# A change to a kernel

A Trainium2 kernel in Tile for eight cores. Each change is traced through the code before it is run; then its result is given, and at the end why.

## The inputs

From the reference program:

~~~python
D_MODEL = 1024
BATCH = 1
SEQ = 2048
DEPTH = 1
CHUNK = 64
A_HEADS = 4
A_HEAD_DIM = 64
A_WIDTH = A_HEADS * A_HEAD_DIM
SGU_BLOCK = 128
B_WIDTH = 256
CONV_WIDTH = 31
C_HEADS = 8
C_HEAD_DIM = 64
C_WIDTH = C_HEADS * C_HEAD_DIM
DECAY_LORA = 64
ICLR_LORA = 64
MIX_WIDTH = A_WIDTH + B_WIDTH + C_WIDTH
PLE_DIM = 256
C_SHIFT_COLS = 3 * C_WIDTH + DECAY_LORA + ICLR_LORA
IN_COLS = 3 * A_WIDTH + 3 * B_WIDTH + C_SHIFT_COLS + C_WIDTH
RMS_EPS = 1e-6
LN_EPS = 1e-5
GN_EPS = 64e-5
DECAY_SCALE = math.exp(-0.5)
kernel_name = "hybrid_sgu_conformer_rwkv7_stream"
_drawn_inputs = setup_float32
def setup_float32(seed: int = 0) -> dict:
    key = jax.random.key(0)
    ks = jax.random.split(key, 40)
    f32 = jnp.float32
    def nrm(k, shape, scale):
        return jax.random.normal(k, shape, f32) * scale
    def gain(k, shape):
        return 1.0 + 0.05 * jax.random.normal(k, shape, f32)
    L = DEPTH
    return {
        'x': nrm(ks[0], (BATCH, SEQ, D_MODEL), 1.0),
        'p': nrm(ks[1], (DEPTH, BATCH, SEQ, PLE_DIM), 1.0),
        'pre_norm_g': gain(ks[2], (L, D_MODEL)),
        'w_in': nrm(ks[3], (L, D_MODEL, IN_COLS), D_MODEL ** -0.5),
        'sgu_ln_g': gain(ks[4], (L, A_WIDTH)),
        'sgu_ln_b': nrm(ks[5], (L, A_WIDTH), 0.01),
        'sgu_w': nrm(ks[6], (L, A_HEADS, SGU_BLOCK, SGU_BLOCK), SGU_BLOCK ** -0.5),
        'sgu_b': 1.0 + nrm(ks[7], (L, A_HEADS, SGU_BLOCK), 0.1),
        'conv_w': nrm(ks[8], (L, CONV_WIDTH, B_WIDTH), CONV_WIDTH ** -0.5),
        'conv_b': nrm(ks[9], (L, B_WIDTH), 0.01),
        'conv_ln_g': gain(ks[10], (L, B_WIDTH)),
        'conv_ln_b': nrm(ks[11], (L, B_WIDTH), 0.01),
        'pw_w': nrm(ks[12], (L, B_WIDTH, B_WIDTH), B_WIDTH ** -0.5),
        'pw_b': nrm(ks[13], (L, B_WIDTH), 0.01),
        'shift_mu': jax.random.uniform(ks[14], (L, C_SHIFT_COLS), f32),
        'w0': nrm(ks[15], (L, C_WIDTH), 0.5),
        'w_up': nrm(ks[16], (L, DECAY_LORA, C_WIDTH), 0.5 * DECAY_LORA ** -0.5),
        'a0': nrm(ks[17], (L, C_WIDTH), 0.5),
        'a_up': nrm(ks[18], (L, ICLR_LORA, C_WIDTH), 0.5 * ICLR_LORA ** -0.5),
        'k_k': 0.85 + nrm(ks[19], (L, C_WIDTH), 0.05),
        'k_a': gain(ks[20], (L, C_WIDTH)),
        'r_k': nrm(ks[21], (L, C_HEADS, C_HEAD_DIM), 0.1),
        'lnx_g': gain(ks[22], (L, C_WIDTH)),
        'lnx_b': nrm(ks[23], (L, C_WIDTH), 0.01),
        'w_out': nrm(ks[24], (L, MIX_WIDTH, D_MODEL), MIX_WIDTH ** -0.5),
        'post_norm_g': gain(ks[25], (L, D_MODEL)),
        'ple_w': nrm(ks[26], (L, PLE_DIM, D_MODEL), PLE_DIM ** -0.5),
        'ple_gate_w': nrm(ks[27], (L, D_MODEL, D_MODEL), D_MODEL ** -0.5),
        'ple_gate_b': nrm(ks[28], (L, D_MODEL), 0.01),
    }
def setup_float32(seed=0):
    import zlib
    import numpy as np
    out = dict(_drawn_inputs(seed))
    spreads = {}
    factors = {'sgu_ln_g': 4.287,
     'sgu_ln_b': 46.773,
     'conv_b': 8.0,
     'conv_ln_g': 4.609,
     'conv_ln_b': 59.558,
     'pw_b': 40.9,
     'k_k': 64.0,
     'lnx_b': 30.131,
     'ple_gate_b': 43.271,
     'sgu_b': 4.385,
     'w_up': 4.712,
     'k_a': 5.031,
     'lnx_g': 6.005}
    for name, (base, spread) in spreads.items():
        noise = np.random.default_rng([zlib.crc32(name.encode()), seed]).standard_normal(out[name].shape)
        drawn = base * np.exp(spread * noise) if base else spread * noise
        out[name] = __import__('jax').numpy.asarray(drawn.astype(out[name].dtype))
    for name, factor in factors.items():
        out[name] = (out[name] * factor).astype(out[name].dtype)
    return out
def setup_inputs():
    return {k: jnp.asarray(v).astype(jnp.bfloat16) for k, v in setup_float32(0).items()}
~~~

## The kernel

This version passes the check below. Parts that the changes do not touch are left out, as marked.

~~~python
import itertools
import math
import numpy as np
import ml_dtypes
from concourse import mybir, bass
from concourse.libnrt import get_dma_mask_from_physical, logical_to_physical_core_id, PhysicalAddress
BF = mybir.dt.bfloat16
F32 = mybir.dt.float32
I32 = mybir.dt.int32
A = mybir.ActivationFunctionType
OP = mybir.AluOpType
DS = math.exp(-0.5)
def input_shard_spec():
    return {}
def consts():
# ... lines 16 to 34 left out
    t2 = np.arange(128)[None, :]
    c[:, 960:1088] = blk * (p[:, None] <= t2)
    c[:, 1088:1216] = p[:, None] // 4 == t2 // 4
# ... lines 38 to 40 left out
def kernel(tc, ins, outs):
    nc = tc.nc
    V, S, G, PE, SY = nc.vector, nc.scalar, nc.gpsimd, nc.tensor, nc.sync
    out = outs[0]
    pid = nc.partition_id()
    RG = [list(range(8))]
    cst_d = nc.inline_tensor(consts(), name="cst_tab")
# ... lines 48 to 50 left out
    with tc.sbuf_pool(name="sb", bufs=1) as sb, tc.sbuf_pool(name="wk", bufs=2) as wk, \
            tc.sbuf_pool(name="big", bufs=1) as big, \
            tc.psum_pool(name="ps", bufs=4) as pp:
        def T(shape, dt, name):
            return sb.tile(shape, dt, name=name)
        def bank(dt=F32, tag="b"):
            n = 512 if dt == F32 else 1024
            return pp.tile([128, n], dt, name=tag)
        def fbank(dt=F32):
            return bank(dt, "f")
# ... lines 61 to 64 left out
        S.activation(warm[:, 4:8], warm[:, 0:4], A.Tanh)
# ... lines 66 to 73 left out
        gateb = T([128, 1024], BF, "gateb")
        for v_ in (vrA, vrB, vrC, w0r, sgub, convb, gateb, wupW, wupA):
            V.memset(v_[:], 0.0)
        xt = T([128, 2, 1024], BF, "xt")
        front_cm = tc.sbuf_pool(name="front", bufs=1)
        front = front_cm.__enter__()
        xh = front.tile([128, 256], BF, name="xh")
        x2 = ins["x"][0]
        mk = T([128, 1], F32, "mk")
        SY.dma_start(out=xh[:], in_=x2[bass.ds((pid * 256 + 2016) % 2048, 32), :].rearrange("t (q c) -> (t q) c", q=4))
        for tt in range(2):
# ... lines 85 to 91 stand in the diff
        rows = {}
        pos = {0: 0, 1: 0, 2: 0}
        def vec(which, q, name, ap, n):
            rows[name] = (which, pos[which])
            vr = (vrA, vrB, vrC)[which]
            q.dma_start(out=vr[pos[which]:pos[which] + n, :], in_=ap)
            pos[which] += n
        def r1(name):
            return ins[name][0].rearrange("(t p) -> t p", p=128)
        vec(0, S, "png", r1("pre_norm_g"), 8)
        vec(0, S, "mu", r1("shift_mu"), 13)
        vec(0, G, "kk", r1("k_k"), 4)
        vec(0, G, "a0", r1("a0"), 4)
        vec(0, G, "ka", r1("k_a"), 4)
        vec(1, G, "cw", ins["conv_w"][0].rearrange("w (t p) -> (w t) p", p=128), 62)
        vec(2, G, "rk", ins["r_k"][0].rearrange("(t h) d -> t (h d)", h=2), 4)
        vec(2, G, "lg", r1("lnx_g"), 4)
        vec(2, G, "lb", r1("lnx_b"), 4)
        vec(2, G, "pwb", r1("pw_b"), 2)
        vec(2, G, "clg", r1("conv_ln_g"), 2)
        vec(2, G, "clb", r1("conv_ln_b"), 2)
        win = ins["w_in"][0].rearrange("(k p) c -> p k c", p=128)
        def wload(name, c0, n, off):
            t = big.tile([128, 8, n], BF, name=name, offset=off * 1024)
# ... lines 116 to 121 stand in the diff
        SY.dma_start(out=w0r[0:1, :], in_=ins["w0"][:, :])
        wr = wload("wr", 1536, 512, 10)
        wv = wload("wv", 2560, 512, 18)
        wB = wload("wB", 768, 768, 26)
        sgw = T([128, 4, 128], BF, "sgw")
        SY.dma_start(out=sgw[:], in_=ins["sgu_w"][0].rearrange("h i j -> i h j"))
        SY.dma_start(out=sgub[0:1, :], in_=ins["sgu_b"][:, :, :].rearrange("o h i -> o (h i)"))
        SY.dma_start(out=convb[0:1, :], in_=ins["conv_b"][:, :])
        lgB = T([128, 256], BF, "lgB")
        SY.dma_start(out=lgB[:], in_=ins["sgu_ln_g"][0].partition_broadcast(128))
        lbB = T([128, 256], BF, "lbB")
        SY.dma_start(out=lbB[:], in_=ins["sgu_ln_b"][0].partition_broadcast(128))
# ... lines 134 to 136 left out
        SY.dma_start(out=pww[:], in_=ins["pw_w"][0].rearrange("(k p) c -> p k c", p=128))
        pt = T([128, 2, 256], BF, "pt")
        SY.dma_start(out=pt[:], in_=ins["p"][0, 0][bass.ds(pid * 256, 256), :].rearrange("(t p) c -> p t c", p=128))
        wple = T([128, 2, 1024], BF, "wple")
        SY.dma_start(out=wple[:], in_=ins["ple_w"][0].rearrange("(k p) c -> p k c", p=128))
        SY.dma_start(out=gateb[0:1, :], in_=ins["ple_gate_b"][:, :])
        pgB = T([128, 1024], BF, "pgB")
        SY.dma_start(out=pgB[:], in_=ins["post_norm_g"][0].partition_broadcast(128))
        mhalf = T([128, 8], F32, "mhalf")
        V.memset(mhalf[:], -0.5)
        def rsqrt_pool(y, u, n):
            G.tensor_tensor(y, u, mhalf[0:u.shape[0], 0:n], OP.pow)
        def rsqrt(u, shape, name):
            sh = list(shape)
            ti = wk.tile(sh, I32, name=name + "_i")
            y = wk.tile(sh, F32, name=name + "_y")
            a = wk.tile(sh, F32, name=name + "_a")
            full = tuple(slice(None) for _ in sh)
            V.tensor_scalar(ti[full], u.bitcast(I32), 1, None, OP.logical_shift_right)
            V.tensor_scalar(y[full].bitcast(I32), ti[full], -1.0, 1597463007.0, OP.mult, OP.add)
            for _ in range(2):
                V.tensor_tensor(a[full], y[full], y[full], OP.mult)
                V.scalar_tensor_tensor(a[full], a[full], -0.5, u, OP.mult, OP.mult)
                V.scalar_tensor_tensor(y[full], a[full], 1.5, y[full], OP.add, OP.mult)
            return y
        class Fill:
# ... lines 163 to 166 left out
            def add(self, *g):
                self.q.append(itertools.chain(*g))
            def go(self, n=1.0):
                ready = list(self.q)
# ... lines 171 to 194 left out
        pvt = bank(BF)
        PE.transpose(pvt[:, 0:128], vrA[:], idn)
        V.tensor_copy(vtA[:], pvt[:, 0:128])
        def col(name, i=0):
            w, c = rows[name]
            return (vtA, vtB, vtC)[w][:, c + i:c + i + 1]
# ... lines 201 to 206 left out
        def derive(name, src, n, m, a):
            doff[name] = dpos[0]
            V.tensor_scalar(dv[:, dpos[0]:dpos[0] + n], colr(src, n), m, a, OP.mult, OP.add)
            dpos[0] += n
        def dcol(name, i=0):
            return dv[:, doff[name] + i:doff[name] + i + 1]
# ... lines 213 to 217 left out
        blk4 = front.tile([128, 128], F32, name="blk4")
        V.tensor_copy(blk4[:], cs_[:, 1088:1216])
        junk = front.tile([128, 1024], BF, name="junk")
        junk2 = front.tile([128, 1024], BF, name="junk2")
        S.activation(junk[:, 0:256], xh[:], A.Square, accum_out=ss[:, 2:3])
        V.scalar_tensor_tensor(junk2[:], xt[:, 0, :], 1.0, xt[:, 0, :], OP.mult, OP.mult, accum_out=ss[:, 0:1])
        S.activation(junk[:], xt[:, 1, :], A.Square, accum_out=ss[:, 1:2])
        pv1 = bank(BF)
        PE.transpose(pv1[:, 0:128], vrB[:], idn)
        V.tensor_copy(vtB[:], pv1[:, 0:128])
        pss = bank()
# ... lines 229 to 235 stand in the diff
        V.tensor_scalar(ms[:, 0:2], ss[:, 0:2], 1.0 / 1024, 1e-6, OP.mult, OP.add)
        rsqrt_pool(rs[:], ms[:], 3)
        cwb = T([128, 62], BF, "cwb")
        BD = T([128, 4, 4, 128], BF, "BD")
        Hs = T([128, 4, 4, 128], BF, "Hs")
# ... lines 241 to 263 stand in the diff
            V.tensor_tensor(hTh[:, :, j], phv[:, :, j],
# ... lines 265 to 273 stand in the diff
        def shifted(dst, wt, c0, mi):
            ps = bank()
            zT(ps[:, 0:257], wt, c0, 31, 257)
            tmp = wk.tile([128, 256], BF, name="shtmp")
            S.activation(tmp[:], ps[:, 0:256], A.Identity, scale=col("mu", mi))
            V.scalar_tensor_tensor(dst, ps[:, 1:257], dcol("omu", mi), tmp[:], OP.mult, OP.add)
        def shifted_ag(dst, wt, c0, mi):
            ps = bank()
            zT(ps[:, 0:257], wt, c0, 31, 257)
            tmp = wk.tile([128, 256], BF, name="shtmp")
            tmq = wk.tile([128, 256], BF, name="shtmq")
            S.activation(tmp[:], ps[:, 0:256], A.Identity, scale=col("mu", mi))
            S.activation(tmq[:], ps[:, 1:257], A.Identity, scale=dcol("omu", mi))
            G.tensor_tensor(dst, tmp[:], tmq[:], OP.add)
        def H(h):
            return slice(h * 64, h * 64 + 64)
# ... lines 290 to 295 left out
        G1 = T([128, 4, 256], BF, "G1")
        G2 = T([128, 4, 256], BF, "G2")
# ... lines 298 to 303 left out
        def g_vecs():
            pv2 = fbank(BF)
            PE.transpose(pv2[:, 0:128], vrC[:], idn)
            V.tensor_copy(vtC[:], pv2[:, 0:128])
            derive("lbh", "lb", 4, 0.5, 0.0)
            derive("clgh", "clg", 2, 0.5, 0.0)
            derive("clbh", "clb", 2, 0.5, 0.0)
            for ct in range(4):
                G.tensor_scalar(rkm[:, ct, :], cs_[:, 512:640], col("rk", ct), 0.5, OP.mult, OP.mult)
        def diag_pool():
            for w in range(31):
                G.tensor_scalar(diag[:, 0, w, :], idn, col("cw", w * 2), 0.5, OP.mult, OP.mult)
        def diag_dve(w0, w1):
            V.tensor_tensor(diag[:, 1, w0:w1, :], idn.unsqueeze(1).to_broadcast([128, w1 - w0, 128]),
                            cwb[:].rearrange("p (w t) -> p t w", t=2)[:, 1, w0:w1].unsqueeze(2).to_broadcast([128, w1 - w0, 128]), OP.mult)
        def ln_tok(dsts, srcs):
            n = len(srcs)
            mv = wk.tile([128, 2, 2], F32, name="bmv")
            for i, src in enumerate(srcs):
# ... lines 323 to 326 left out
            V.tensor_scalar(ve[:, 0:n], mv[:, 0:n, 1], 1e-5, None, OP.add)
            rr = wk.tile([128, 2], F32, name="brr")
            rsqrt_pool(rr[:, 0:n], ve[:, 0:n], n)
            for i, (dst, src) in enumerate(zip(dsts, srcs)):
                V.tensor_scalar(dst, src, mv[:, i, 0:1], rr[:, i:i + 1], OP.subtract, OP.mult)
        sgb = T([128, 512], BF, "sgb")
        def g_Bz():
            for ct in range(2):
                pv_, pg_ = fbank(), fbank()
# ... lines 336 to 339 left out
                th = wk.tile([128, 286], BF, name="th286")
                S.activation(th[:], pg_[:, 0:286], A.Tanh, scale=0.5)
                V.scalar_tensor_tensor(y2[:, ct, :], th[:], 1.0, pv_[:, 0:286], OP.add, OP.mult)
            pgb = fbank()
# ... lines 344 to 346 left out
            th = wk.tile([128, 512], BF, name="th512")
            S.activation(th[:], pgb[:], A.Tanh, scale=0.5)
            V.scalar_tensor_tensor(sgb[:], th[:], 1.0, pgb[:], OP.add, OP.mult)
        def g_conv():
            for tt in range(2):
                pc = fbank()
                PE.matmul(pc[:, 0:256], lhsT=E0, rhs=convb[:], start=True, stop=False)
# ... lines 354 to 359 left out
                ln_tok([cn[:, tt, :]], [pc[:, 0:256]])
            yield WAIT
            pb = fbank(BF)
            pcn = pb[:, 0:512].rearrange("p (a t) -> p a t", a=2)
            for ct in range(2):
                for tt in range(2):
                    PE.transpose(pcn[:, ct, tt * 128:(tt + 1) * 128], cn[:, tt, ct * 128:(ct + 1) * 128], idn)
            yield 0.3
            for ct in range(2):
# ... lines 369 to 375 stand in the diff
            for co in range(2):
                for ci in range(2):
                    PE.matmul(ppw[:, co * 256:(co + 1) * 256], lhsT=pww[:, ci, co * 128:(co + 1) * 128], rhs=s2[:, ci, :],
                              start=(ci == 0), stop=(ci == 1))
            yield WAIT
            for ct in range(2):
                tb = wk.tile([128, 256], BF, name="tb256")
                S.activation(tb[:], ppw[:, ct * 256:(ct + 1) * 256], A.Identity, scale=0.5, bias=col("pwb", ct))
                V.scalar_tensor_tensor(OUT[:, 2 + ct, :], tb[:], 0.5, sgb[:, ct * 256:(ct + 1) * 256], OP.mult, OP.mult)
        def g_A():
            pvs = [fbank() for _ in range(2)]
            for tt in range(2):
                for k in range(8):
                    PE.matmul(pvs[tt][:, 0:256], lhsT=hT[:, k, 32 + tt * 128:160 + tt * 128], rhs=wA[:, k, 256:512],
# ... lines 390 to 393 left out
            for tt in range(2):
                G.tensor_tensor(vn[:, tt, :], vn[:, tt, :], lgB[:], OP.mult)
                G.tensor_tensor(vn[:, tt, :], vn[:, tt, :], lbB[:], OP.add)
            pb = fbank(BF)
            for h in range(4):
                PE.transpose(pb[:, h * 128:(h + 1) * 128], sgw[:, h, :], idn)
            S.activation(WT[:], pb[:, 0:512].rearrange("p (a t) -> p a t", a=4), A.Copy)
            V.memset(WT[64:128, :, 0:64], 0.0)
            yield WAIT
            pu, pga = fbank(), fbank()
# ... lines 404 to 406 left out
            th = wk.tile([128, 512], BF, name="th512")
            S.activation(th[:], pga[:], A.Tanh, scale=0.5)
            sga = wk.tile([128, 512], BF, name="sg512")
            V.scalar_tensor_tensor(sga[:], th[:], 1.0, pga[:], OP.add, OP.mult)
# ... lines 411 to 415 left out
            pmx = fbank()
            for h in range(4):
                o = pmx[H(h % 2), (h // 2) * 256:(h // 2) * 256 + 256]
                PE.matmul(o, lhsT=E0[:, 0:64], rhs=sgub[:, h * 128:(h + 1) * 128].unsqueeze(1).to_broadcast([128, 2, 128]), start=True, stop=False)
# ... lines 420 to 424 left out
        def g_done(name):
            done.append(name)
            yield 0.01
        def g_gc():
            for g2 in range(2):
                pz, pbn = fbank(), fbank()
                for j in range(2):
                    ct = g2 * 2 + j
                    zT(pz[:, j * 256:(j + 1) * 256], wg, ct * 128, 32, 256)
                    PE.matmul(pbn[:, j * 256:(j + 1) * 256], lhsT=rkm[:, ct, :], rhs=rkp[:, ct, :], start=True, stop=True)
                    yield
                th = wk.tile([128, 512], BF, name="th512")
                S.activation(th[:], pz[:], A.Tanh, scale=0.5)
                sgc = wk.tile([128, 512], BF, name="sg512")
                V.scalar_tensor_tensor(sgc[:], th[:], 1.0, pz[:], OP.add, OP.mult)
                bv = wk.tile([128, 512], BF, name="bv512")
                V.tensor_tensor(bv[:], pbn[:], vT[:, g2 * 2:g2 * 2 + 2, :].rearrange("p a t -> p (a t)"), OP.mult)
# ... lines 442 to 448 stand in the diff
            pb = fbank(BF)
            for k in range(2):
                for tt in range(2):
                    PE.transpose(pb[:, k * 256 + tt * 128:k * 256 + tt * 128 + 128], pt[:, tt, k * 128:(k + 1) * 128], idn)
            S.activation(pT[:], pb[:, 0:512].rearrange("p (a t) -> p a t", a=2), A.Copy, scale=0.5)
            yield 0.3
            for tt in range(2):
                for n in range(2):
                    pl = fbank()
                    for k in range(2):
                        PE.matmul(pl[:], lhsT=pT[:, k, tt * 128:(tt + 1) * 128], rhs=wple[:, k, n * 512:(n + 1) * 512],
                                  start=(k == 0), stop=(k == 1))
                    S.activation(ple[:, tt, n * 512:(n + 1) * 512], pl[:], A.Copy)
                    yield 0.5
        lo_ = T([128, 256], BF, "lora")
        thw = front.tile([128, 2, 512], BF, name="thw")
        PL = T([128, 4, 4], F32, "PL")
        tha = front.tile([128, 4, 256], BF, name="tha")
        iP = front.tile([128, 4, 4, 64], BF, name="iP")
        kT = front.tile([128, 4, 256], BF, name="kT")
        rT = front.tile([128, 4, 256], BF, name="rT")
        sq = front.tile([128, 4, 256], BF, name="sq")
        rie = front.tile([128, 16, 64], BF, name="rie")
        kk = front.tile([128, 4, 256], BF, name="kkn")
        bb = front.tile([128, 4, 256], BF, name="bb")
        mm = front.tile([128, 4, 256], BF, name="mm")
        kp = front.tile([128, 4, 256], BF, name="kp")
# ... lines 476 to 480 left out
        for ct in range(4):
            shifted(kT[:, ct, :], wkk, ct * 128, 4 + ct)
            S.activation(sq[:, ct, :], kT[:, ct, :], A.Square, scale=col("kk", ct))
# ... lines 484 to 486 left out
        S.activation(lo_[0:64, :], lo_[0:64, :], A.Tanh)
        shifted(rT[:, 0, :], wr, 0, 0)
        pn = bank()
        for tt in range(2):
            for ct in range(4):
                o = tt * 8 + ct * 2
                PE.matmul(pn[:, o:o + 2], lhsT=sq[:, ct, tt * 128:(tt + 1) * 128], rhs=cs_[:, 640:642], start=True, stop=True)
        nn = T([128, 16], F32, "nn")
        V.tensor_scalar(nn[:], pn[:, 0:16], 1e-12, None, OP.max)
        ri = rsqrt(nn[:], [128, 16], "ri")
        V.tensor_copy(rie[:, 0:8], ri[:, 0:8].unsqueeze(2).to_broadcast([128, 8, 64]))
        S.activation(rie[:, 8:16], ri[:, 8:16].unsqueeze(2).to_broadcast([128, 8, 64]), A.Copy)
        diag_dve(8, 16)
        shifted(rT[:, 1, :], wr, 128, 1)
        for tt in range(2):
            pw_ = bank()
            PE.matmul(pw_[:], lhsT=E0, rhs=w0r[:], start=True, stop=False)
            PE.matmul(pw_[:], lhsT=lo_[:, tt * 128:(tt + 1) * 128], rhs=wupW[:], start=False, stop=True)
            S.activation(thw[:, tt, :], pw_[:], A.Tanh, scale=0.5)
        for g2 in range(2):
            pa_ = bank()
            for j in range(2):
                ct = g2 * 2 + j
                PE.matmul(pa_[:, j * 256:(j + 1) * 256], lhsT=wupA[:, ct * 128:(ct + 1) * 128], rhs=lo_[:], start=True, stop=True)
            for j in range(2):
                ct = g2 * 2 + j
                S.activation(tha[:, ct, :], pa_[:, j * 256:(j + 1) * 256], A.Tanh, bias=dcol("a0h", ct), scale=0.5)
# ... lines 514 to 516 left out
        for g2 in range(2):
            pc_ = bank()
            PE.matmul(pc_[:], lhsT=E0, rhs=cs_[:, 1216:1472].unsqueeze(1).to_broadcast([128, 2, 256]), start=True, stop=False)
            for j in range(2):
                ct = g2 * 2 + j
                for tt in range(2):
                    o = pc_[:, j * 256 + tt * 128:j * 256 + (tt + 1) * 128]
                    PE.matmul(o, lhsT=thw[:, tt, ct * 128:(ct + 1) * 128], rhs=cs_[:, 960:1088], start=False, stop=(j == 1 and tt == 1))
            cv = pc_[:].rearrange("p (j c t) -> p j c t", j=2, c=4)
            gs = slice(g2 * 2, g2 * 2 + 2)
            S.activation(P[:, gs, :, 1:65], cv, A.Exp, scale=-0.5 * DS)
            S.activation(iP[:, gs], cv, A.Exp, scale=0.5 * DS)
            S.activation(PL[:, gs], cv[:, :, :, 63], A.Exp, scale=-0.5 * DS)
        shifted(rT[:, 3, :], wr, 384, 3)
        fill.add(g_Bz(), g_conv(), g_done("c"))
        fill.add(g_A(), g_gc(), g_done("a"))
        for ct in range(4):
            G.tensor_scalar(mm[:, ct, :], tha[:, ct, :], dcol("kah", ct), dcol("omka", ct), OP.mult, OP.add)
            G.tensor_tensor(kp[:, ct, :], kT[:, ct, :], mm[:, ct, :], OP.mult)
        for ct in range(4):
            G.tensor_tensor(rkp[:, ct, :], rT[:, ct, :], kp[:, ct, :], OP.mult)
        for ct in range(4):
            pr = bank()
# ... lines 540 to 557 left out
        SY.dma_start(out=wo[:], in_=ins["w_out"][0].rearrange("(k p) c -> p k c", p=128))
        coll = tc.collective(replica_groups=RG, shared_outs=[EV[:]], sems=1)
# ... lines 560 to 579 left out
        X = [mid.tile([128, 4, 256], BF, name="X%d" % c) for c in range(4)]
# ... lines 581 to 592 left out
        for ct in range(4):
# ... lines 594 to 598 left out
        for hh in range(2):
# ... lines 600 to 604 left out
        def evac(dst, src, scale=1.0):
# ... lines 606 to 680 left out
        for m in (2, 4, 8, 16, 32):
# ... lines 682 to 691 left out
            TTn = stage("TT", lambda u: [(g(A2, u), g(TT, u)), (id64[H(half_of(u, lay))], g(TT, u))], lay, stay=last)
# ... lines 693 to 695 left out
            if not last:
                lay = "X" if lay == "Y" else "Y"
        assert lay == "Y"
        for g4 in range(2):
            pbs = [bank() for _ in range(2)]
            pvs = [pb[:].rearrange("p (a t) -> p a t", a=4) for pb in pbs]
            for s4 in range(4):
                sl = g4 * 4 + s4
                for q in range(2):
                    for hh in range(2):
                        PE.matmul(pvs[hh][H(q), s4, :], lhsT=TT[H(hh), q, sl, :], rhs=RH[H(hh), q, sl, :], start=True, stop=True)
            for hh in range(2):
                evac(WU[:, g4 * 4:g4 * 4 + 4, :, hh, :], pvs[hh].rearrange("p a (j t) -> p a j t", j=2))
        def wu(u, j):
            ct, hh, cp, q = u
            return WU[H(q), ct * 2 + cp, j, hh, :]
# ... lines 712 to 718 left out
        blkm = cs_[:, 512:640].unsqueeze(1).to_broadcast([128, 4, 128])
        def wu2(ct, c, j):
            return WU[H(c % 2), ct * 2 + c // 2, j].rearrange("p h t -> p (h t)")
        def maps(c0):
            cs4 = (c0, c0 + 1)
            cp = c0 // 2
            pg = [bank() for _ in range(2)]
            for ct in range(4):
                for i in range(3):
                    for q in range(2):
                        o = pg[q][:, ct * 128:(ct + 1) * 128]
                        e0 = 1536 - 64 * max(0, i - 1)
                        e_ = cs_[H(q), e0:e0 + 128]
                        if i == 0:
                            PE.matmul(o, lhsT=wu2(ct, cs4[q], 0), rhs=Bk[H(q), cp, ct, :], start=True, stop=False)
                        else:
                            PE.matmul(o, lhsT=e_, rhs=e_, start=False, stop=(i == 2))
            ph_ = [bank() for _ in range(2)]
            for ct in range(4):
                for i in range(2):
                    for q in range(2):
                        o = ph_[q][:, ct * 128:(ct + 1) * 128]
                        if i == 0:
                            PE.matmul(o, lhsT=Bk[H(q), cp, ct, :], rhs=wu2(ct, cs4[q], 1), start=True, stop=False)
                        else:
                            PE.matmul(o, lhsT=Kk[H(q), cp, ct, :], rhs=Vk[H(q), cp, ct, :], start=False, stop=True)
            for q in range(2):
                V.tensor_tensor(BD[:, cs4[q]], pg[q][:].rearrange("p (a t) -> p a t", a=4), blkm, OP.mult)
                for hh in range(2):
                    S.activation(Hs[H(hh), cs4[q], :, H(hh)], ph_[q][:].rearrange("p (a t) -> p a t", a=4)[H(hh), :, H(hh)], A.Copy)
        def chain(c):
            for g2 in range(2):
                pb = bank()
                for j in range(2):
                    ct = g2 * 2 + j
                    o = pb[:, j * 256:(j + 1) * 256]
                    if c == 0:
                        PE.matmul(o[:, 0:128], lhsT=BD[:, c, ct, :], rhs=idn, start=True, stop=True)
                        PE.matmul(o[:, 128:256], lhsT=idn, rhs=Hs[:, c, ct, :], start=True, stop=True)
                    else:
                        PE.matmul(o, lhsT=BD[:, c, ct, :], rhs=X[c - 1][:, ct, :], start=True, stop=False)
                        PE.matmul(o[:, 128:256], lhsT=idn, rhs=Hs[:, c, ct, :], start=False, stop=True)
                if g2 == 0:
                    V.tensor_tensor(X[c][:, 0:2, :], pb[:].rearrange("p (a t) -> p a t", a=2),
                                    PL[:, 0:2, c:c + 1].to_broadcast([128, 2, 256]), OP.mult)
                else:
                    for j in range(2):
                        S.activation(X[c][:, 2 + j, :], pb[:, j * 256:(j + 1) * 256], A.Copy, scale=PL[:, 2 + j, c:c + 1])
# ... lines 767 to 772 left out
        fill.go(1.2)
        chain(2)
        fill.go(1.0)
        chain(3)
        fill.go(1.0)
        SD = late.tile([128, 4, 128], BF, name="SD")
        pb = bank(BF)
        pv = pb[:, 0:512].rearrange("p (a t) -> p a t", a=4)
        for ct in range(4):
# ... lines 782 to 788 stand in the diff
        cc.wait_inc(sem, n_, acquire=[EV[:]])
        coll.__exit__(None, None, None)
        Y0 = [bank() for _ in range(2)]
        yv0 = [Y0[q][:].rearrange("p (a t) -> p a t", a=8) for q in range(2)]
        for ct in range(4):
            for hh in range(2):
                for cp in range(2):
                    for i in range(2):
                        for q in range(2):
                            u = (ct, hh, cp, q)
                            o = yv0[q][H(hh), ct * 2 + cp, :]
# ... lines 800 to 804 left out
        for q in range(2):
            S.activation(Yc[:, :, :, q, :], Y0[q][:].rearrange("p (ct cp t) -> p ct cp t", ct=4, cp=2), A.Copy)
        pqs = [bank() for _ in range(2)]
        for ct in range(4):
            for cp in range(2):
                for hh in range(2):
                    for q in range(2):
                        u = (ct, hh, cp, q)
                        PE.matmul(pqs[q][:].rearrange("p (a t) -> p a t", a=8)[H(hh), ct * 2 + cp, :], lhsT=wu(u, 0), rhs=ml(u, 0, 1),
                                  start=True, stop=True)
        for q in range(2):
            V.tensor_tensor(QT[:, :, :, q, :], pqs[q][:].rearrange("p (ct cp t) -> p ct cp t", ct=4, cp=2),
                            ARv[:, :, :, q, 1, :], OP.add)
        while "a" not in done:
            fill.go(1)
        wga = big.tile([128, 8, 1024], BF, name="wga", offset=26 * 1024)
        SY.dma_start(out=wga[:], in_=ins["ple_gate_w"][0].rearrange("(k p) c -> p k c", p=128))
        pmix = {}
        xq = big.tile([128, 2, 1024], BF, name="xq", offset=48 * 1024)
        def g_xq():
            for tt in range(2):
                for n in range(2):
                    ns = slice(n * 512, (n + 1) * 512)
                    G.tensor_tensor(xq[:, tt, ns], xt[:, tt, ns], late_t["ple"][:, tt, ns], OP.add)
            yield 0.1
        def g_mix(tt):
            while len(done) < 2:
                yield WAIT
            for n in range(2):
                pmix[tt, n] = fbank()
                for k in range(4):
                    PE.matmul(pmix[tt, n][:], lhsT=OUT[:, k, tt * 128:(tt + 1) * 128], rhs=wo[:, k, n * 512:(n + 1) * 512], start=(k == 0), stop=False)
                    yield 0.25
        fill.add(g_ple(), g_xq(), g_mix(0))
        Qp = late.tile([128, 4, 2, 2, 64], BF, name="Qp")
        V.tensor_copy(Qp[:, :, 0, 0, :], QT[:, :, 0, 0, :])
        yb = [bank() for _ in range(2)]
        for tt in range(2):
            for ct in range(4):
                PE.matmul(yb[tt][:, ct * 128:(ct + 1) * 128], lhsT=idn, rhs=Yc[:, ct, tt].rearrange("p b t -> p (b t)"), start=(ct == 0), stop=False)
        fill.go(1)
        for tt in range(2):
            for ct in range(4):
                for c in range(max(1, tt * 2), tt * 2 + 2):
                    q, cp = c % 2, c // 2
                    PE.matmul(yb[tt][:, ct * 128 + q * 64:ct * 128 + (q + 1) * 64], lhsT=X[c - 1][:, ct, 128:256], rhs=QT[:, ct, cp, q, :],
                              start=False, stop=False)
        for c in range(1, 4):
            q, cp = c % 2, c // 2
            pb = bank()
            for ct in range(4):
                PE.matmul(pb[:, ct * 64:(ct + 1) * 64], lhsT=X[c - 1][:, ct, 0:128], rhs=QT[:, ct, cp, q, :], start=True, stop=True)
            evac(Qp[:, :, cp, q, :], pb[:, 0:256].rearrange("p (a t) -> p a t", a=4))
        V.tensor_copy(SS[:, 1], EV[:, 0, :, 64:128])
        for j in range(1, 7):
            pvs = [bank()[:, 0:256].rearrange("p (a t) -> p a t", a=4) for _ in range(2)]
            for hh in range(2):
                PE.matmul(pvs[hh][H(hh)], lhsT=id64[H(hh)], rhs=EV[H(hh), j, :, 64:128], start=True, stop=False)
            for ct in range(4):
                for hh in range(2):
                    PE.matmul(pvs[hh][H(hh), ct, :], lhsT=EV[H(hh), j, ct, 0:64], rhs=SS[H(hh), j, ct, :], start=False, stop=(ct == 3))
            V.tensor_copy(SS[H(0), j + 1], pvs[0][H(0)])
            S.activation(SS[H(1), j + 1], pvs[1][H(1)], A.Copy)
            fill.go(0.25)
        fill.flush()
        for hh in range(2):
            V.tensor_copy(Sbd[H(hh), :, hh * 64:hh * 64 + 64], SS[H(hh), bass.ds(pid, 1), :, :].rearrange("p o a t -> p (o a) t"))
        tail = tc.manual_schedule(engines={mybir.EngineType.DVE, mybir.EngineType.Activation})
# ... lines 873 to 912 stand in the diff
        x1s = [fin([128, 1024], "x1_%d" % tt, 58 + 2 * tt) for tt in range(2)]
        x1Ts = [fin([128, 8, 128], "x1T_%d" % tt, 62 + 2 * tt) for tt in range(2)]
        t1s = [fin([128, 4, 128], "gt1%d" % tt, tt) for tt in range(2)]
        sm = T([128, 4], F32, "sm")
        sv = T([128, 2], F32, "sv")
        pr2 = T([128, 2], F32, "pr2")
        NS = [slice(0, 512), slice(512, 1024)]
        def pr_mm(tt):
            pr_ = bank()
            for ct in range(4):
                PE.matmul(pr_[:, ct * 128:(ct + 1) * 128], lhsT=gre[tt][:, ct * 2:ct * 2 + 2, :].rearrange("p a b -> p (a b)"),
                          rhs=idn, start=True, stop=True)
            return pr_[:].rearrange("p (a t) -> p a t", a=4)
        def gn(tt, prv):
            for h2 in range(2):
                cs2 = slice(h2 * 2, h2 * 2 + 2)
                V.tensor_tensor(t1s[tt][:, cs2], prv[:, cs2], yg[:, tt, cs2], OP.mult)
                V.tensor_tensor(OUT[:, 4 + h2 * 2:6 + h2 * 2, TS(tt)], t1s[tt][:, cs2], G2[:, cs2, TS(tt)], OP.add)
        def mix(tt, h2):
            for n in range(2):
                for k in (4 + 2 * h2, 5 + 2 * h2):
                    PE.matmul(pmix[tt, n][:], lhsT=OUT[:, k, TS(tt)], rhs=wo[:, k, NS[n]], start=False, stop=(k == 7))
        def square(tt):
# ... lines 936 to 944 stand in the diff
                for k in range(4):
# ... lines 946 to 976 stand in the diff
        gn(0, prv0)
        gn(1, prv1)
# ... lines 979 to 1007 stand in the diff
            base = arm.logical - rank
            root = PhysicalAddress.from_phys(int(logical_to_physical_core_id(base)))
# ... lines 1010 to 1027 stand in the diff
        order.__exit__(None, None, None)
~~~

## The check

Each version is built for the chip and then run in the instruction-level simulator with its race detector on. The run must end, and the outputs must be finite and agree with the reference within bounds. A version can fail by a data race, a semaphore race, a deadlock, NaN or inf, wrong values, a read of memory that it has not written, or a refusal by the build. The simulator fills memory that was never written with NaN and refuses most reads of bytes that still belong to an earlier tile. Tile gives a tile its slot at its first write; tiles of one tag take their slots in the order in which the code first writes them, while other ready work may be reordered; a deadlock over slots is found when the kernel is built. The race detector takes semaphore waits and drains, with what follows from them, as order. Queue order serves between TensorE's matmuls and transposes, except in the row-tile case below; on another engine it does not order a compute instruction's write after an earlier compute instruction's read, whatever the distance. It also counts as data races, when nothing orders them, two engines on one PSUM bank and 32-partition quadrant, reads included; two matmuls from different row tiles of one tiling mode into one bank and quadrant; and two Pool instructions in which different Q7 cores both read or both write the same 16 partitions, the cores being counted from each operand's start partition. A wait on an engine's compute instruction covers its earlier compute instructions. Most reads of SBUF or PSUM bytes last written under another tensor's name are refused, padding included.

## Change 1, to the kernel above

~~~diff
--- before.py
+++ after.py
@@ -85,7 +85,8 @@
             SY.dma_start(out=xt[:, tt, :], in_=x2[bass.ds(pid * 256 + tt * 128, 128), :])
         SY.dma_start(out=mk[:], in_=msk_d[bass.ds(pid, 1), :].rearrange("o p -> p o"))
         cs_ = T([128, 1664], BF, "cst")
-        S.dma_start(out=cs_[:], in_=cst_d[:, :])
+        S.dma_start(out=cs_[:, 0:128], in_=cst_d[:, 0:128])
+        S.dma_start(out=cs_[:, 1088:1216], in_=cst_d[:, 1088:1216])
         idn = cs_[:, 0:128]
         id64 = cs_[:, 448:512]
         E0 = cs_[:, 704:832]
@@ -116,6 +117,8 @@
             SY.dma_start(out=t[:], in_=win[:, :, c0:c0 + n])
             return t
         wkk = wload("wkk", 2048, 512, 2)
+        SY.dma_start(out=cs_[:, 128:1088], in_=cst_d[:, 128:1088])
+        SY.dma_start(out=cs_[:, 1216:1664], in_=cst_d[:, 1216:1664])
         wl = wload("wl", 3072, 128, 0)
         SY.dma_start(out=wupW[0:64, :], in_=ins["w_up"][0])
         SY.dma_start(out=wupA[64:128, :], in_=ins["a_up"][0])
@@ -229,7 +232,7 @@
         PE.matmul(pss[:, 0:1], lhsT=blk4[:], rhs=ss[:, 2:3], start=True, stop=True)
         pwm = fbank()
         for _ in range(6):
-            PE.matmul(pwm[:], lhsT=idn, rhs=cs_[:, 0:512], start=True, stop=True)
+            PE.matmul(pwm[:], lhsT=idn, rhs=idn.unsqueeze(1).to_broadcast([128, 4, 128]), start=True, stop=True)
         ms = T([128, 3], F32, "ms")
         rs = T([128, 3], F32, "rs")
         V.tensor_scalar(ms[:, 2:3], pss[:, 0:1], 1.0 / 1024, 1e-6, OP.mult, OP.add)
@@ -241,23 +244,23 @@
         Sbd = T([128, 4, 128], BF, "Sbd")
         hT = T([128, 8, 288], BF, "hT")
         png = colr("png", 8)
-        xs = front.tile([128, 2, 1024], BF, name="xs")
-        xhs = front.tile([128, 256], BF, name="xhs")
-        V.tensor_scalar(xhs[:], xh[:], rs[:, 2:3], mk[:, 0:1], OP.mult, OP.mult)
-        V.tensor_scalar(xs[:, 0, :], xt[:, 0, :], rs[:, 0:1], None, OP.mult)
-        V.tensor_scalar(xs[:, 1, :], xt[:, 1, :], rs[:, 1:2], None, OP.mult)
+        dg = front.tile([128, 3, 128], BF, name="dg")
+        V.tensor_scalar(dg[:, 2], idn, rs[:, 2:3], mk[:, 0:1], OP.mult, OP.mult)
+        V.tensor_scalar(dg[:, 0], idn, rs[:, 0:1], None, OP.mult)
+        V.tensor_scalar(dg[:, 1], idn, rs[:, 1:2], None, OP.mult)
         for z_ in (Hs, Sbd):
             G.memset(z_[:], 0.0)
         G.tensor_scalar(cwb[:], colr("cw", 62), 0.5, None, OP.mult)
-        ph = bank(BF)
+        ph = bank()
         for j in range(2):
-            PE.transpose(ph[:, j * 128:(j + 1) * 128], xhs[:, j * 128:(j + 1) * 128], idn)
-        px0 = bank(BF)
-        px1 = bank(BF)
-        for tt, p_ in ((0, px0), (1, px1)):
-            for k in range(8):
-                PE.transpose(p_[:, k * 128:(k + 1) * 128], xs[:, tt, k * 128:(k + 1) * 128], idn)
-        pxr = [p_[:].rearrange("p (k t) -> p k t", k=8) for p_ in (px0, px1)]
+            PE.matmul(ph[:, j * 128:(j + 1) * 128], lhsT=xh[:, j * 128:(j + 1) * 128], rhs=dg[:, 2], start=True, stop=True)
+        px0 = [fbank() for _ in range(2)]
+        px1 = [bank() for _ in range(2)]
+        for g2 in range(2):
+            for tt, p_ in ((0, px0), (1, px1)):
+                for k in range(4):
+                    PE.matmul(p_[g2][:, k * 128:(k + 1) * 128], lhsT=xt[:, tt, (g2 * 4 + k) * 128:(g2 * 4 + k + 1) * 128], rhs=dg[:, tt], start=True, stop=True)
+        pxr = [[b_[:].rearrange("p (k t) -> p k t", k=4) for b_ in p_] for p_ in (px0, px1)]
         phv = ph[:, 0:256].rearrange("p (j t q) -> p q j t", j=2, q=4)
         hTh = hT[:, :, 0:32].rearrange("p (q j) t -> p q j t", j=2)
         for j in range(2):
@@ -265,9 +268,9 @@
                             png.rearrange("p (q j) -> p q j", j=2)[:, :, j:j + 1].to_broadcast([128, 4, 32]), OP.mult)
         for g2 in range(2):
             ks = slice(g2 * 4, g2 * 4 + 4)
-            V.tensor_tensor(hT[:, ks, 32:160], pxr[0][:, ks], png[:, ks].unsqueeze(2).to_broadcast([128, 4, 128]), OP.mult)
+            V.tensor_tensor(hT[:, ks, 32:160], pxr[0][g2], png[:, ks].unsqueeze(2).to_broadcast([128, 4, 128]), OP.mult)
         for k in range(8):
-            S.activation(hT[:, k, 160:288], pxr[1][:, k, :], A.Identity, scale=col("png", k))
+            S.activation(hT[:, k, 160:288], pxr[1][k // 4][:, k % 4, :], A.Identity, scale=col("png", k))
         def zT(dst, wt, c0, lo, n):
             for k in range(8):
                 PE.matmul(dst, lhsT=wt[:, k, c0:c0 + 128], rhs=hT[:, k, lo:lo + n], start=(k == 0), stop=(k == 7))
@@ -369,7 +372,7 @@
                 th = wk.tile([128, 256], BF, name="th256")
                 hv = wk.tile([128, 256], BF, name="hv256")
                 S.activation(th[:], pcn[:, ct, :], A.Tanh, scale=dcol("clgh", ct), bias=dcol("clbh", ct))
-                V.tensor_scalar(hv[:], pcn[:, ct, :], col("clg", ct), col("clb", ct), OP.mult, OP.add)
+                S.activation(hv[:], pcn[:, ct, :], A.Identity, scale=col("clg", ct), bias=col("clb", ct))
                 V.scalar_tensor_tensor(s2[:, ct, :], th[:], 1.0, hv[:], OP.add, OP.mult)
             yield WAIT
             ppw = fbank()
@@ -442,7 +445,7 @@
                 for j in range(2):
                     ct = g2 * 2 + j
                     G.tensor_scalar(G1[:, ct, :], sgc[:, j * 256:(j + 1) * 256], col("lg", ct), 0.5, OP.mult, OP.mult)
-                    V.scalar_tensor_tensor(G2[:, ct, :], bv[:, j * 256:(j + 1) * 256], dcol("lbh", ct),
+                    G.scalar_tensor_tensor(G2[:, ct, :], bv[:, j * 256:(j + 1) * 256], dcol("lbh", ct),
                                            sgc[:, j * 256:(j + 1) * 256], OP.add, OP.mult)
         def g_ple():
             ple = late_t["ple"] = big.tile([128, 2, 1024], BF, name="ple", offset=44 * 1024)
@@ -782,7 +785,7 @@
             PE.transpose(pv[:, ct, :], X[3][:, ct, 0:128], idn)
         for hh in range(2):
             S.activation(SD[H(hh), :, 0:64], pv[H(hh), :, hh * 64:hh * 64 + 64], A.Copy)
-            V.tensor_copy(SD[H(hh), :, 64:128], X[3][H(hh), :, 128 + hh * 64:192 + hh * 64])
+            G.tensor_copy(SD[H(hh), :, 64:128], X[3][H(hh), :, 128 + hh * 64:192 + hh * 64])
         (sem,) = cc.sems
         n_ = cc.remote_dma_broadcast_einops(EV[:].rearrange("p r a b -> p r (a b)"), SD[:].rearrange("p a b -> p (a b)"),
                                             remote_sem=sem, repeat="R p f -> S p R f")
@@ -873,40 +876,40 @@
         tail.__enter__()
         yg = big.tile([128, 2, 4, 128], BF, name="yg", offset=42 * 1024)
         sqy = late.tile([128, 2, 4, 128], BF, name="sqy")
-        gr = T([128, 2, 8], F32, "gr")
+        gr = T([128, 4], F32, "gr")
+        va = T([128, 16], F32, "gva")
         def fin(shape, name, off):
             return big.tile(shape, BF, name=name, offset=int(off * 1024))
         gre = [fin([128, 8, 64], "gre%d" % tt, 70 + tt) for tt in range(2)]
-        va = [T([128, 8], F32, "gva%d" % tt) for tt in range(2)]
         def TS(tt):
             return slice(tt * 128, (tt + 1) * 128)
         for tt in range(2):
             for ct in range(4):
                 PE.matmul(yb[tt][:, ct * 128:(ct + 1) * 128], lhsT=Sbd[:, ct, :], rhs=Qp[:, ct, tt].rearrange("p b t -> p (b t)"), start=False, stop=(ct == 3))
         ybv = [yb[tt][:].rearrange("p (a t) -> p a t", a=4) for tt in range(2)]
-        psts = []
+        V.tensor_tensor(yg[:, 1], ybv[1], G1[:, :, TS(1)], OP.mult)
+        psts = [bank() for _ in range(2)]
         for tt in range(2):
             S.activation(sqy[:, tt], ybv[tt], A.Square)
-            pst = bank()
-            psts.append(pst)
-            for ct in range(4):
-                PE.matmul(pst[:, ct * 2:ct * 2 + 2], lhsT=sqy[:, tt, ct, :], rhs=cs_[:, 642:644], start=True, stop=True)
-        V.tensor_tensor(yg[:, 1], ybv[1], G1[:, :, TS(1)], OP.mult)
-        V.tensor_scalar(va[0][:], psts[0][:, 0:8], 64e-5, None, OP.add)
-        G.tensor_tensor(gr[:, 0], va[0][:], mhalf[:], OP.pow)
+            for ct in range(4):
+                PE.matmul(psts[tt][:, ct * 2:ct * 2 + 2], lhsT=sqy[:, tt, ct, :], rhs=cs_[:, 642:644], start=True, stop=True)
+            V.tensor_scalar(va[:, tt * 8:tt * 8 + 8], psts[tt][:, 0:8], 64e-5, None, OP.add)
+            if tt == 0:
+                rsqrt_pool(gr[:], va[:, 0:4], 4)
+        gr1 = rsqrt(va[:, 4:16], [128, 12], "r8")
         V.tensor_tensor(yg[:, 0], ybv[0], G1[:, :, TS(0)], OP.mult)
-        V.tensor_scalar(va[1][:], psts[1][:, 0:8], 64e-5, None, OP.add)
-        gr1 = rsqrt(va[1][:], [128, 8], "r8")
         fill.add(g_mix(1))
         fill.flush()
-        S.activation(gre[0][:], gr[:, 0].unsqueeze(2).to_broadcast([128, 8, 64]), A.Copy)
-        S.activation(gre[1][:], gr1[:].unsqueeze(2).to_broadcast([128, 8, 64]), A.Copy)
+        S.activation(gre[0][:, 0:4], gr[:].unsqueeze(2).to_broadcast([128, 4, 64]), A.Copy)
+        S.activation(gre[0][:, 4:8], gr1[:, 0:4].unsqueeze(2).to_broadcast([128, 4, 64]), A.Copy)
+        S.activation(gre[1][:], gr1[:, 4:12].unsqueeze(2).to_broadcast([128, 8, 64]), A.Copy)
         late_cm.__exit__(None, None, None)
         mid_cm.__exit__(None, None, None)
         eo_cm = tc.sbuf_pool(name="eo", bufs=1, reuse_waits="tile")
         eo = eo_cm.__enter__()
-        EO = [eo.tile([128, 8, 512], BF, name="EO%d" % i) for i in range(4)]
-        ocm = tc.collective(replica_groups=RG, shared_outs=[e_[:] for e_ in EO], sems=4)
+        PIECES = [(0, 0, 256), (0, 256, 256), (0, 512, 512), (1, 0, 512), (1, 512, 512)]
+        EO = [eo.tile([128, 8, w], BF, name="EO%d" % i) for i, (_, _, w) in enumerate(PIECES)]
+        ocm = tc.collective(replica_groups=RG, shared_outs=[e_[:] for e_ in EO], sems=len(PIECES))
         oc = ocm.__enter__()
         ple = late_t["ple"]
         ofs = [fin([128, 1024], "of_%d" % tt, 66 + 2 * tt) for tt in range(2)]
@@ -936,9 +939,15 @@
             for n in range(2):
                 jk = wk.tile([128, 512], BF, name="th512")
                 S.activation(jk[:], pmix[tt, n][:], A.Square, scale=1.0 / 32, accum_out=sm[:, tt * 2 + n:tt * 2 + n + 1])
+        dgr = T([128, 2, 128], BF, "dgr")
+        def mgain(tt):
+            for n in range(2):
+                V.tensor_tensor(x1s[tt][:, NS[n]], pmix[tt, n][:], pgB[:, NS[n]], OP.mult)
         def scale(tt):
             V.tensor_scalar(sv[:, tt:tt + 1], sm[:, tt * 2:tt * 2 + 1], sm[:, tt * 2 + 1:tt * 2 + 2], 1e-6, OP.add, OP.add)
             rsqrt_pool(pr2[:, tt:tt + 1], sv[:, tt:tt + 1], 1)
+        def rdiag(tt):
+            V.tensor_scalar(dgr[:, tt], idn, pr2[:, tt:tt + 1], None, OP.mult)
         def xT(tt, fb):
             px = [fb() for _ in range(2)]
             for n in range(2):
@@ -946,31 +955,27 @@
                     PE.matmul(px[n][:, k * 128:(k + 1) * 128], lhsT=xt[:, tt, n * 512 + k * 128:n * 512 + (k + 1) * 128], rhs=idn,
                               start=(k == 0), stop=False)
             return px
-        def res0(tt):
-            V.scalar_tensor_tensor(x1s[tt][:, NS[0]], pmix[tt, 0][:], pr2[:, tt:tt + 1], pgB[:, NS[0]], OP.mult, OP.mult)
-            S.activation(x1s[tt][:, NS[1]], pmix[tt, 1][:], A.Copy, scale=pr2[:, tt:tt + 1])
-            V.tensor_tensor(x1s[tt][:, NS[1]], x1s[tt][:, NS[1]], pgB[:, NS[1]], OP.mult)
         def res1(tt, px):
             for n in range(2):
                 for k in range(4):
-                    PE.matmul(px[n][:, k * 128:(k + 1) * 128], lhsT=x1s[tt][:, n * 512 + k * 128:n * 512 + (k + 1) * 128], rhs=idn,
+                    PE.matmul(px[n][:, k * 128:(k + 1) * 128], lhsT=x1s[tt][:, n * 512 + k * 128:n * 512 + (k + 1) * 128], rhs=dgr[:, tt],
                               start=False, stop=(k == 3))
                 S.activation(x1Ts[tt][:, n * 4:n * 4 + 4], px[n][:].rearrange("p (k t) -> p k t", k=4), A.Copy)
         def xsum(tt):
             for n in range(2):
-                V.tensor_tensor(xq[:, tt, NS[n]], x1s[tt][:, NS[n]], xq[:, tt, NS[n]], OP.add)
-        def gate_mm(tt, n):
+                V.scalar_tensor_tensor(xq[:, tt, NS[n]], x1s[tt][:, NS[n]], pr2[:, tt:tt + 1], xq[:, tt, NS[n]], OP.mult, OP.add)
+        def gate_mm(tt, c0, w):
             pg2 = bank()
-            PE.matmul(pg2[:], lhsT=E0, rhs=gateb[:, NS[n]], start=True, stop=False)
+            PE.matmul(pg2[:, 0:w], lhsT=E0, rhs=gateb[:, c0:c0 + w], start=True, stop=False)
             for k in range(8):
-                PE.matmul(pg2[:], lhsT=x1Ts[tt][:, k, :], rhs=wga[:, k, NS[n]], start=False, stop=(k == 7))
+                PE.matmul(pg2[:, 0:w], lhsT=x1Ts[tt][:, k, :], rhs=wga[:, k, c0:c0 + w], start=False, stop=(k == 7))
             return pg2
-        def gate_el(tt, n, pg2):
+        def gate_el(tt, c0, w, pg2):
             th = wk.tile([128, 512], BF, name="th512")
-            S.activation(th[:], pg2[:], A.Tanh, scale=0.5)
+            S.activation(th[:, 0:w], pg2[:, 0:w], A.Tanh, scale=0.5)
             t2 = wk.tile([128, 512], BF, name="us512")
-            V.tensor_tensor(t2[:], th[:], ple[:, tt, NS[n]], OP.mult)
-            V.tensor_tensor(ofs[tt][:, NS[n]], t2[:], xq[:, tt, NS[n]], OP.add)
+            V.tensor_tensor(t2[:, 0:w], th[:, 0:w], ple[:, tt, c0:c0 + w], OP.mult)
+            V.tensor_tensor(ofs[tt][:, c0:c0 + w], t2[:, 0:w], xq[:, tt, c0:c0 + w], OP.add)
         prv0 = pr_mm(0)
         prv1 = pr_mm(1)
         px0_ = xT(0, bank)
@@ -979,29 +984,33 @@
         mix(0, 0)
         mix(0, 1)
         square(0)
+        mgain(0)
         scale(0)
         mix(1, 0)
         mix(1, 1)
-        res0(0)
         square(1)
-        scale(1)
+        rdiag(0)
         px1_ = xT(1, fbank)
         res1(0, px0_)
+        mgain(1)
+        scale(1)
         xsum(0)
-        g00 = gate_mm(0, 0)
-        res0(1)
-        gate_el(0, 0, g00)
-        g01 = gate_mm(0, 1)
+        rdiag(1)
+        gs = [(tt, c0, w) for tt, c0, w in PIECES]
+        pgs = {}
+        pgs[0] = gate_mm(*gs[0])
+        gate_el(*gs[0], pgs[0])
+        pgs[1] = gate_mm(*gs[1])
+        gate_el(*gs[1], pgs[1])
+        pgs[2] = gate_mm(*gs[2])
         res1(1, px1_)
         xsum(1)
-        gate_el(0, 1, g01)
-        g10 = gate_mm(1, 0)
-        gate_el(1, 0, g10)
-        g11 = gate_mm(1, 1)
-        gate_el(1, 1, g11)
+        gate_el(*gs[2], pgs[2])
+        for i in range(3, len(gs)):
+            pgs[i] = gate_mm(*gs[i])
+            gate_el(*gs[i], pgs[i])
         tail.__exit__(None, None, None)
-        (s0, s1, s2_, s3) = oc.sems
-        sems = [s0, s1, s2_, s3]
+        sems = list(oc.sems)
         outv = out[0].rearrange("(r h p) c -> h p r c", h=2, p=128)
         for arm in tc.SwitchCoreId([mybir.EngineType.Pool, mybir.EngineType.SP], n=128):
             rank = arm.logical % 8
@@ -1010,18 +1019,16 @@
             if rank == 0:
                 cnt = sum(bin(get_dma_mask_from_physical(int(logical_to_physical_core_id(base + r)), root.phys)).count("1") for r in range(1, 8))
                 oc.wait_entry_barrier(synchronizes=[])
-                for i in range(4):
+                for i in range(len(PIECES)):
                     oc.wait_inc(sems[i], cnt, acquire=[EO[i][:]])
-                for i in range(4):
-                    tt, n = i // 2, i % 2
-                    ns = slice(n * 512, (n + 1) * 512)
+                for i, (tt, c0, w) in enumerate(PIECES):
+                    ns = slice(c0, c0 + w)
                     SY.dma_start(out=outv[tt][:, 0, ns], in_=ofs[tt][:, ns])
                     SY.dma_start(out=outv[tt][:, 1:8, ns], in_=EO[i][:, 1:8, :])
             else:
                 mask = get_dma_mask_from_physical(int(arm), root.phys)
-                for i in range(4):
-                    tt, n = i // 2, i % 2
-                    oc.remote_dma(EO[i][:, rank, :], ofs[tt][:, n * 512:(n + 1) * 512], remote_sem=sems[i],
+                for i, (tt, c0, w) in enumerate(PIECES):
+                    oc.remote_dma(EO[i][:, rank, :], ofs[tt][:, c0:c0 + w], remote_sem=sems[i],
                                   pid=root.pnc, routing_id=root.rid, dma_engine_mask=mask)
         ocm.__exit__(None, None, None)
         eo_cm.__exit__(None, None, None)
~~~

### Trace

1. The hunks, in order.
   - The `cs_` load becomes four DMAs: columns 0:128 and 1088:1216 on S, then 128:1088 and 1216:1664 on SY after `wkk`.
   - The warm-up matmul takes a broadcast `idn`.
   - `xs`, `xhs` and the transposes become matmuls against `dg` (three scaled diagonals). `px0` takes two "f" banks, `px1` two "b" banks, and `ph` is F32.
   - The `hT` evacuations follow the new bank lists.
   - `hv` moves from V to S, `G2` from V to Pool, and the `SD` right half from V to Pool.
   - The tail merges `va`, splits the inverse root into 4 Pool columns and 12 V columns, and has five `PIECES`, five `EO` tiles and five semaphores.
   - `res0` gives way to `mgain`, `rdiag` and a scaled `xsum`. `gate_mm` and `gate_el` take a column and a width. The final sends and stores loop over `PIECES`.

2. Does the split table leave a hole? The ranges 0:128, 128:1088, 1088:1216 and 1216:1664 tile 0:1664 exactly, with matching source columns. Early readers are `idn` (0:128), `blk4` (1088:1216) and the warm-up. The warm-up no longer reads 0:512, and its rhs is 4×128 = 512 columns for `pwm[:]`. `E0` (704:832) and `blkm` (512:640) lie in the SY part. They are ordinary tile reads after the DMA in program order, so the semaphore for those bytes is generated.

3. Do the diagonals give the old values? For `tt=0, g2=0, k=0`, `lhsT=xt[:, 0, 0:128]` and `rhs=dg[:, 0]` give out[c, t] = xt[t, c]·rs[t], the scaled transpose. For `g2=1, k=3` the columns are 896:1024, going to bank columns 384:512. The V reader `pxr[0][g2]` covers `ks`. The S reader `pxr[1][k // 4][:, k % 4, :]` at k=7 reads bank 1, block 3, which matches. For `ph`, row (t q) becomes column (t q), and `phv` decodes "(j t q)" over 256 columns. The diagonal rounds the scale to bf16, about 0.2 percent per token, in place of a rounding per element. Every matmul has `start=True`; the Trainium skill's PSUM page says this clears bits and not data, so four blocks in one bank keep their values.

4. Are the banks enough? Tags "b" and "f" have 4 slots each. The visible "b" order is `pvt`, `pv1`, `pss`, `ph`, `px1[0]`, `px1[1]`. The fifth waits for `pvt`, whose reader `V.tensor_copy(vtA...)` needs nothing later. "f" holds `pwm`, `px0[0]`, `px0[1]`. No cycle. V reads the `px0` banks and S the `px1` banks, so those two engines share no bank there.

5. Is `hv` on S legal? It reads bf16 `pcn` in PSUM with `col` scale and bias, both from `vtC`. S already takes `col("mu", ...)` as scale and `col("pwb", ct)` as bias. `th` and `hv` are now both on S, which removes a V access to that bank.

6. `G.scalar_tensor_tensor(G2...)`: `bv`, `sgc`, `dv` and `G2` are all SBUF, so the PSUM ban is not touched. All operands start at partition 0 across 128 partitions, the same cores as the `G1` instruction beside it. The Trainium skill does not give a list that admits or bars this op on Pool. No printed line refuses it.

7. `G.tensor_copy(SD[H(hh), :, 64:128], X[3][H(hh), ...])`: both operands are SBUF. Trip hh=0 uses partitions 0–63 on cores 0–3. Trip hh=1 starts at 64, so cores 0–3 serve 64–127, where a 128-partition Pool op uses cores 4–7. Do they meet another core on the same memory? The two trips touch disjoint partitions. X[3] is written by V and S in `chain(3)` (`V.tensor_tensor(X[c][:, 0:2, :]` and the S copies). No printed Pool instruction reads X[3] or writes `SD` otherwise. The waits on V and S come with the dependency. Earlier Pool work from `fill` (`vn`, `G1`, `G2`) uses other bytes of partitions 64–127 with cores 4–7. If the detector counts partitions without regard to address, those neighbours matter, and the order of fill work around `chain(3)` is in left-out lines. This stays a residual risk.

8. The S copies fill `SD` columns 0:64 and Pool fills 64:128, for both halves. All 128 columns are written before the broadcast reads them.

9. `va` columns: tt=0 writes 0:8, tt=1 writes 8:16. `gr` is the root of 0:4; `gr1` is the root of 4:16, index i being column 4+i. `gre[0][:, 4:8]` takes `gr1[:, 0:4]` = columns 4:8. `gre[1]` takes `gr1[:, 4:12]` = columns 8:16. These match. Pool reads 0:4 while V writes 8:16, which are disjoint bytes. `mhalf` has 8 columns and 4 are used.

10. `yb[1]` is read by V (`yg[:, 1]`) and then by S (`sqy`); `yb[0]` by S and then by V. Both are same-tensor bank pairs, which Tile serializes. V's queue is yg1, va0, va1, root, yg0; S's is sqy0, sqy1. sqy1 waits for yg1, and yg1 waits only for PE and the earlier `G1`. No cycle.

11. Tail slots: "f" holds the four `pmix` tiles. `px1_` needs two of them, so `pmix[0, *]` must be released. Its readers are `square(0)` and `mgain(0)`, both before `xT(1, fbank)` in the code. "b" holds `prv0`, `prv1` and two `px0_` tiles. Pieces 0 and 1 take the `prv` slots after `gn`; piece 2 takes a `px0_` slot after `res1(0)`; piece 3 takes the other; piece 4 reuses piece 0's slot. S's order is square0, square1, the res1(0) copies, tanh 0, tanh 1, the res1(1) copies. The res1(1) copies need `dgr[:, 1]`. V makes it before gate_el 0, from `scale(1)`, which follows `square(1)`. Nothing waits on a later item.

12. Arithmetic: `x1s` is now mix·g, unscaled. `res1` multiplies by `dgr`, and `xsum` by `pr2`. Both `mgain` calls precede the reads. Every consumer of `x1s` printed here is converted.

13. Pieces: tt=0 has 0:256, 256:512, 512:1024; tt=1 has 0:512, 512:1024. Each column appears once. `EO` widths are 256, 256, 512, 512, 512, in total 8·2048·2 = 32 KiB, as before. Semaphores number 5, sends 5, waits 5, each with the same `cnt`. The store reads `EO[i][:, 1:8, :]`, written by ranks 1 to 7; row 0 is not read.

14. Weighing: values, banks, semaphores and slots close. The riskiest new access is the Pool copy of partitions 64–127 on cores 0–3. For the bytes of `X[3]` it is closed by the wait on `chain(3)`'s V and S writes; the partitions shared by different cores stay the residual risk of step 7. A data race there is the main alternative, and a refusal of the Pool `scalar_tensor_tensor` comes second. The forecast is a pass.

Verdict before the run: it passes the check (chance of passing: 66 in 100).

### Result

The version was refused by the build.

~~~text
ValueError: I-2154: Engine Pool is invalid for TensorScalarPtr instruction. Must be DVE. A scalar_tensor_tensor runs only on the Vector engine (DVE), and the compiler refuses the program. Use nc.vector.scalar_tensor_tensor
~~~

## Trying a fix

I-2154 says that a TensorScalarPtr instruction, issued by a `scalar_tensor_tensor`, is valid only on DVE and was given to Pool. Change 1 has one such line: in `g_gc`, `V.scalar_tensor_tensor(G2[:, ct, :], ...)` became `G.scalar_tensor_tensor(...)`. Step 6 checked memory space and cores only, and took the absence of a printed refusal for admission. The other printed `scalar_tensor_tensor` calls, `xsum` included, are on V. A repair that keeps `G2` on Pool has to form (bv + lbh) · sgc from operations that Pool already runs. `G.tensor_scalar` with a column scalar and `G.tensor_tensor` both stand in the accepted kernel. Two such calls keep `G2` on Pool, where the change wanted it. The sum can go back into its own columns of `bv`, which nothing else reads afterwards in the printed lines.

~~~diff
--- before.py
+++ after.py
@@ -446,6 +446,6 @@
                     ct = g2 * 2 + j
                     G.tensor_scalar(G1[:, ct, :], sgc[:, j * 256:(j + 1) * 256], col("lg", ct), 0.5, OP.mult, OP.mult)
-                    G.scalar_tensor_tensor(G2[:, ct, :], bv[:, j * 256:(j + 1) * 256], dcol("lbh", ct),
-                                           sgc[:, j * 256:(j + 1) * 256], OP.add, OP.mult)
+                    G.tensor_scalar(bv[:, j * 256:(j + 1) * 256], bv[:, j * 256:(j + 1) * 256], dcol("lbh", ct), None, OP.add)
+                    G.tensor_tensor(G2[:, ct, :], bv[:, j * 256:(j + 1) * 256], sgc[:, j * 256:(j + 1) * 256], OP.mult)
         def g_ple():
             ple = late_t["ple"] = big.tile([128, 2, 1024], BF, name="ple", offset=44 * 1024)
~~~

The refused instruction is gone, and both replacements have accepted forms on Pool. They start at partition 0 over 128 partitions, so each core meets only its own data, and Tile orders the product after the sum. No tile is added. The sum is now rounded to bf16 once more, a small error. What remains is what the refusal hid: the `SD` copy on Pool from partition 64, the SBUF total with `dgr`, and the tail's slots. A pass is more likely than not. Chance of passing: 73 in 100.

The patched version passed the check.

The pass confirms that the TensorScalarPtr on Pool was the only fault the check found; the patched version was not run on a chip. The patch cures the fault: `G2` is still formed on Pool, now by two admitted instructions. It gives up the fused form and its single rounding. No other printed line needs the same mend. The other hunks passed together, and no run tested one of them alone.

## Why change 1 failed

The rule that decides the case comes from the build: this instruction has to be issued on the Vector engine. The shapes, the dtypes and the SBUF placement of the operands play no part. Before the change the line was issued on `V`, like every other printed `scalar_tensor_tensor`, and that is what protected it.

On a chip. The build refuses this version, so no program exists and nothing reaches a chip.

The trace in hindsight. Step 6 reached the right line and then let it go: "No printed line refuses it." That closes a step on the absence of a rule. The printed code gave a warning. Its Pool compute calls before the change are `tensor_tensor`, `tensor_scalar` and `memset`, while each `scalar_tensor_tensor` is on `V`, even in `g_gc`, where the neighbouring `G1` line is already on `G`. That pattern does not prove a refusal, but it left the new pairing of engine and op without a precedent in the printed code. The `tensor_copy` that moves to Pool has no printed precedent either, but the Trainium skill's GPSIMD Engine Reference lists that op among the engine's common operations. Step 14 should therefore have ranked the `scalar_tensor_tensor` first instead of second to a race.

Step 7 also left a "residual risk" over partitions shared by different cores at other addresses. The patched version keeps that `SD` copy unchanged and passed, so the copy did not fail the check there.

To carry over. When an instruction moves from the Vector engine to Pool, check that the op itself exists on Pool, apart from whether its operands avoid PSUM. A `scalar_tensor_tensor` must stay on the Vector engine. If the work is to run on Pool, form it from operations that Pool admits, here a `tensor_scalar` and a `tensor_tensor`.
